# A change to a kernel

A Trainium2 kernel in raw Bass. Each change is traced through the code before it is run; then its result is given, and at the end why.

## The inputs

From the reference program:

~~~python
D_MODEL = 1024
BATCH = 1
SEQ = 512
DEPTH = 2
CHUNK = 64
EPS = 1e-6
PLE_DIM = 256
D_FF = 2816
FFN_RES = 0.5
N_EVEN = (DEPTH + 1) // 2
N_ODD = DEPTH // 2
GLA_HEADS = 4
GLA_V = D_MODEL // 2
GLA_DV = GLA_V // GLA_HEADS
GLA_QK = GLA_V // 2
GLA_DK = GLA_QK // GLA_HEADS
GLA_RANK = 16
GLA_GATE_TEMP = 16.0
LRU_WIDTH = D_MODEL // 2
LRU_BLOCKS = 8
LRU_BW = LRU_WIDTH // LRU_BLOCKS
CONV_W = 4
LRU_C = 8.0
MIX0_SPLITS = [int(c) for c in np.cumsum([GLA_QK, GLA_QK, GLA_V, GLA_V, GLA_RANK, LRU_WIDTH])]
MIX0_COLS = 2 * GLA_QK + 2 * GLA_V + GLA_RANK + 2 * LRU_WIDTH
MIX0_OUT = GLA_V + LRU_WIDTH
HG_DK = 128
HG_HEADS = D_MODEL // HG_DK
HG_DV = 128
HG_K = HG_HEADS * HG_DK
HG_V = HG_HEADS * HG_DV
MIX1_SPLITS = [HG_K, 2 * HG_K, 2 * HG_K + HG_V]
MIX1_COLS = 2 * HG_K + 2 * HG_V
MLA_HEADS = 8
QK_NOPE_DIM = 64
QK_ROPE_DIM = 32
V_HEAD_DIM = 64
Q_LORA_RANK = 256
KV_LORA_RANK = 128
QK_HEAD_DIM = QK_NOPE_DIM + QK_ROPE_DIM
D_ATTN = MLA_HEADS * V_HEAD_DIM
def setup_inputs(seed=0):
    out = dict(first_inputs(seed))
    for name, value in second_inputs(seed + 1).items():
        if name != "x":
            out[name + "_2"] = value
    return out
def setup_inputs(seed=0):
    import zlib
    import numpy as np
    out = dict(_drawn_inputs(seed))
    spreads = {}
    factors = {'ple_norm': 4.833,
     'gla_gate_bias': 3.187,
     'gla_head_norm': 2.734,
     'lru_conv_b': 2.976,
     'lru_ba': 8.0,
     'lru_bx': 8.0,
     'hgrn_lb_logits': 8.0,
     'hgrn_head_norm': 2.746,
     'norm2_w_2': 2.731,
     'b_ada_2': 3.376,
     'q_a_norm_w_2': 8.0,
     'kv_a_norm_w_2': 8.0,
     'q_nope_norm_w_2': 8.0,
     'q_pe_norm_w_2': 8.0,
     'k_nope_norm_w_2': 8.0,
     'k_pe_norm_w_2': 8.0,
     'conv_b_2': 8.0,
     'd_skip_2': 3.068,
     'ssd_norm_w_2': 4.032}
    for name, (base, spread) in spreads.items():
        noise = np.random.default_rng([zlib.crc32(name.encode()), seed]).standard_normal(out[name].shape)
        drawn = base * np.exp(spread * noise) if base else spread * noise
        out[name] = __import__('jax').numpy.asarray(drawn.astype(out[name].dtype))
    for name, factor in factors.items():
        out[name] = (out[name] * factor).astype(out[name].dtype)
    return out
~~~

## The kernel

This version passes the check below. Parts that the changes do not touch are left out, as marked.

~~~python
import numpy as np
from contextlib import ExitStack
import concourse.bass as bass
from concourse import mybir
F32 = mybir.dt.float32
F32R = mybir.dt.float32r
I32 = mybir.dt.int32
ALU = mybir.AluOpType
ACT = mybir.ActivationFunctionType
AX = mybir.AxisListType
MUL, ADD, SUB, MAX, MIN = ALU.mult, ALU.add, ALU.subtract, ALU.max, ALU.min
D, S, NF, FT, EPS = 1024, 512, 2816, 22, 1e-6
RAW, SUBS = 3, 3
class Queue:
    def __init__(self, sem):
        self.sem, self.n, self.ops, self.seen = sem, 0, [], {}
    def wait(self, *events):
        for e in events:
            if e is None:
                continue
            if isinstance(e, list):
                self.wait(*e)
                continue
            sem, v = e
            if self.seen.get(sem.name, 0) < v:
                self.seen[sem.name] = v
                self.ops.append((None, sem, v))
    def do(self, fn, *events):
        self.wait(*events)
        self.n += 1
        self.ops.append((fn, self.sem, 1))
        return self.sem, self.n
    def dma(self, fn, sem, *events):
        self.wait(*events)
        self.ops.append((fn, sem, 16))
    def quiet(self, fn):
        self.ops.append((fn, None, 0))
    def run(self, eng):
        for fn, sem, v in self.ops:
            if fn is None:
                eng.wait_ge(sem, v)
            elif sem is None:
                fn(eng)
            else:
                fn(eng).then_inc(sem, v)
class Act(Queue):
    def f(self, out, in_, func, *ev, **kw):
        return self.do(lambda e: e.activation(out, in_, func, **kw), *ev)
class Alu(Queue):
    def tt(self, out, a, b, op, *ev):
        return self.do(lambda e: e.tensor_tensor(out, a, b, op), *ev)
    def ts(self, out, a, s1, op0, *ev, s2=None, op1=None):
        if op1 is None:
            return self.do(lambda e: e.tensor_scalar(out, a, s1, None, op0), *ev)
        return self.do(lambda e: e.tensor_scalar(out, a, s1, s2, op0, op1), *ev)
    def stt(self, out, a, s, b, op0, op1, *ev):
        return self.do(lambda e: e.scalar_tensor_tensor(out=out, in0=a, scalar=s, in1=b, op0=op0, op1=op1), *ev)
    def copy(self, out, a, *ev):
        return self.do(lambda e: e.tensor_copy(out, a), *ev)
    def recip(self, out, a, *ev):
        return self.do(lambda e: e.reciprocal(out, a), *ev)
    def scan(self, out, m, a, *ev):
        return self.do(lambda e: e.tensor_tensor_scan(out, m, a, 0.0, MUL, ADD), *ev)
    def rmax(self, out, a, *ev):
        return self.do(lambda e: e.tensor_reduce(out, a, AX.X, MAX), *ev)
    def set(self, out, v, *ev):
        return self.do(lambda e: e.memset(out, v), *ev)
    def select(self, out, pattern, base, mult, op, fill, *ev):
        return self.do(lambda e: e.affine_select(out=out, in_=out, compare_op=op, fill=fill, base=base,
                                                 pattern=pattern, channel_multiplier=mult), *ev)
class Pe(Queue):
    def mms(self, items, *ev):
        self.wait(*ev)
        for it in items[:-1]:
            self.quiet(self.one(it))
        return self.do(self.one(items[-1]))
    @staticmethod
    def one(it):
        out, l, r, a, z = it
        return lambda e: e.matmul(out, l, r, start=a, stop=z, skip_group_check=True)
    def trs(self, items, *ev):
        self.wait(*ev)
        for o, i, d in items[:-1]:
            self.quiet(lambda e, o=o, i=i, d=d: e.transpose(o, i, d))
        o, i, d = items[-1]
        return self.do(lambda e: e.transpose(o, i, d))
class Bank:
    def __init__(self, ap):
        self.ap, self.free, self.busy = ap, [], False
    def rel(self, *ev):
        self.free, self.busy = list(ev), False
class Sub:
    pass
INS = ['x', 'p', 'ffn_norm', 'ffn_w1', 'ffn_w3', 'ffn_w2', 'mix_norm', 'ple_norm', 'ple_proj', 'ple_gate',
# ... lines 95 to 100 left out
STAGES = [("ffn", 0, 0), ("mix0",), ("ffn", 0, 1), ("ple", 0), ("ffn", 1, 0), ("mix1",), ("ffn", 1, 1),
          ("ple", 1), ("final",), ("mix2", 0), ("ffn2", 0), ("mix2", 1), ("ffn2", 1)]
ADA_PER_FFN = 12
def build(nc, I, out, stages):
    ctx = ExitStack()
    with ctx:
        def sem(name):
            return ctx.enter_context(nc.semaphore(name))
        off = [nc.sbuf_base + (-nc.sbuf_base) % 64]
        def sb(name, shape, dt=F32, alias=None):
            n = 4 * int(np.prod(shape[1:]))
            o = off[0] if alias is None else alias
            if alias is None:
                off[0] += n + (-n) % 32
            t = place(name, shape, dt, o)
            return t, o
        def place(name, shape, dt, o):
            return nc.alloc_sbuf_tensor_at(name, shape, dt, offset=o)
        x, _ = sb("x", [128, 8, S])
        hh, o_h = sb("hh", [128, 8, S], F32R)
        hl, o_l = sb("hl", [128, 8, S], F32R)
# ... lines 122 to 130 left out
        VT, _ = sb("VT", [128, 3 * 128])
        ident, _ = sb("ident", [128, 128])
        ones, _ = sb("ones", [128, 128])
# ... lines 134 to 136 left out
        Z = {n: sb(f"Z{n}", [128, 64])[0] for n in ("256", "128", "64", "32", "k")}
        R, _ = sb("R", [128, S])
        sq = [sb(f"sq{i}", [128, S])[0] for i in range(2)]
        acc, _ = sb("acc", [128, S])
        T1 = [sb(f"T1{i}", [128, S])[0] for i in range(2)]
        T3 = [sb(f"T3{i}", [128, S])[0] for i in range(2)]
        ada = [sb("ada", [128, 256])[0]]
        mod, _ = sb("mod", [128, 96])
        G, _ = sb("G", [128, 8])
        small, _ = sb("small", [128, 160])
        assert off[0] <= nc.sbuf_top, (off[0], nc.sbuf_top)
        psum = [ctx.enter_context(nc.psum_tensor(f"ps{i}", [128, S], F32)) for i in range(8)]
# ... lines 149 to 153 left out
        def A(i, n=1):
            return ar[:, i, :] if n == 1 else ar[:, i:i + n, :]
        def misc_dma(dst, src, *ev):
            act.dma(lambda e: e.dma_start(dst, src), s_misc, *ev)
            misc[0] += 16
            return s_misc, misc[0]
        banks = [Bank(p) for p in psum]
        turn = [0]
        def bank():
            for _ in range(8):
                b = banks[turn[0] % 8]
                turn[0] += 1
                if not b.busy:
                    b.busy = True
                    return b
            raise AssertionError("no bank")
        chunks, subs = [], []
        def chunk(key, kt, width, pieces, parts, kind="mm"):
            n = len(chunks)
            chunks.append((kt, width, pieces, len(parts)))
            for i, pt in enumerate(parts):
                subs.append((key, n, *pt, *((0, kt) if len(pt) == 2 else ()), kind, i == len(parts) - 1))
        def wide(key, W, c0, n, k0=0, kt=8):
            for c in range(0, n, 256):
                w = min(256, n - c)
                chunk(key, kt, w, [(0, W[k0:k0 + kt * 128, c0 + c:c0 + c + w])],
                      [(i, 128) for i in range(0, w, 128)])
        def tall(key, W, c0, n):
            for c in range(c0, c0 + n, 512):
                for k in range(2):
                    chunk(key, 4, 512, [(0, W[512 * k:512 * k + 512, c:c + 512])], [(0, 512, 0, 2), (0, 512, 2, 2)])
        ada_next = [0]
        def plan_ada(n):
            for _ in range(n):
                i = ada_next[0]
                if i < 48:
                    l, c = divmod(i, 24)
                    chunk(("ada", i), 8, 256, [(0, I['w_ada_2'][l][:, c * 256:c * 256 + 256])], [(0, 256)], "ada")
                    ada_next[0] += 1
        def plan_ffn(key, w1, w3, w2, with_ada):
            for j in range(11):
                wide(key, w1, j * 256, 256)
                wide(key, w3, j * 256, 256)
                if with_ada:
                    plan_ada(1)
            if with_ada:
                plan_ada(ADA_PER_FFN - 11)
            for m in range(4):
                for k0, kt in ((0, 8), (8, 8), (16, 6)):
                    wide(key, w2, m * 256, 256, k0 * 128, kt)
        for st in stages:
            if st[0] == "ffn":
                plan_ffn(st, I['ffn_w1'][st[1], st[2]], I['ffn_w3'][st[1], st[2]], I['ffn_w2'][st[1], st[2]], True)
            elif st[0] == "mix0":
                W = I['m0_w_in'][0]
                for c, n in ((1536, 128), (256, 256), (0, 256)):
                    wide(st, W, c, n)
                tall(st, W, 512, 512)
                for c in (1552, 1024, 2064):
                    wide(st, W, c, 512)
                wide(st, I['m0_w_out'][0], 0, 1024)
            elif st[0] == "mix1":
                W = I['m1_w_in'][0]
# ... lines 217 to 220 left out
                wide(st, I['m1_w_out'][0], 0, 1024)
            elif st[0] == "ple":
                wide(st, I['ple_gate'][st[1]], 0, 1024)
                chunk(st, 2, 1024, [(0, I['ple_proj'][st[1]])], [(0, 512), (512, 512)])
            elif st[0] == "mix2":
                l = st[1]
                W = I['w_in_2'][l]
                plan_ada(48 - ada_next[0])
                chunk(st, 8, 128, [(0, W[:, 384:416]), (32, W[:, 1952:1960]), (40, W[:, 416:504])], [(0, 128)])
                wide(st, W, 0, 256)
# ... lines 231 to 239 left out
            elif st[0] == "ffn2":
                l = st[1]
                W = I['w_gate_up_2'][l]
# ... lines 243 to 249 left out
        def send():
# ... lines 251 to 256 left out
            v = raw[s][:, 0:kt * width].rearrange("p (t n) -> p t n", t=kt)
            sp_q.wait(raw_free[s])
            for c, src in pieces:
                if len(src.shape) == 2:
# ... lines 261 to 274 left out
        mod_ev = [None]
        def split(limit):
            while done_subs[0] < len(subs):
                key, n, c, w, t0, tn, kind, last = subs[done_subs[0]]
                if kind == "mm" and done_subs[1] > limit:
                    return
                if kind == "ada" and consts_ready[0] is None:
                    return
                done_subs[0] += 1
                kt, width, _, _ = chunks[n]
                src = raw[n % RAW][:, 0:kt * width].rearrange("p (t n) -> p t n", t=kt)[:, t0:t0 + tn, c:c + w]
                if kind == "mm":
                    g = done_subs[1]
                    done_subs[1] += 1
                    s = g % SUBS
                    hi = wh[s][:, 0:tn * w].rearrange("p (t n) -> p t n", t=tn)
                    lo = wl[s][:, 0:tn * w].rearrange("p (t n) -> p t n", t=tn)
                    e1 = act.f(hi, src, ACT.Copy, raw_ev[n], sub_free[s])
                    e2 = dve.tt(lo, src, hi.bitcast(F32), SUB, e1)
                    t = Sub()
                    t.key, t.hi, t.lo, t.ev, t.slot, t.kt = key, hi, lo, [e1, e2], s, tn
                    ready[g] = t
                    e = [e1, e2]
                else:
                    ada_sums()
                    i = key[1]
                    a = ada[0]
                    e = dve.ts(a[:, :], src[:, 0, :], c_act[:, 0:1], MUL, raw_ev[n], ada_free[0], consts_ready[0])
                    for t in range(1, 8):
                        e = dve.stt(a[:, :], src[:, t, :], c_act[:, t:t + 1], a[:, :], MUL, ADD, e)
                    ada_wait.append((i, a, e, used[0]))
                    e = [e]
                if last:
                    raw_free[n % RAW] = e
                    send()
        def ada_sums(late=0):
            while ada_wait and ada_wait[0][3] + late <= used[0]:
                i, a, e, _ = ada_wait.pop(0)
                b = bank()
                e = pe.mms([(b.ap[:, h:h + 1], a[:, 128 * h:128 * h + 128], ones[:, 0:1], True, True)
                            for h in range(2)], e, b.free)
                ada_free[0] = [e]
                mod_ev[0] = dve.tt(mod[:, 2 * i:2 * i + 2], b.ap[:, 0:2], VT[:, vec_at["b_ada"] + 2 * i:vec_at["b_ada"] + 2 * i + 2], ADD, e)
                b.rel(mod_ev[0])
        used = [0]
        def take(key):
            g = used[0]
            used[0] += 1
            ada_sums(2)
            split(g + SUBS - 1)
            t = ready.pop(g)
            assert t.key == key, (t.key, key)
            return t
        def give(t, e):
            sub_free[t.slot] = [e]
        def three(out, w, k, cols, a_h, a_l, start, stop, tok=False):
            H, L = w.hi[:, k, cols], w.lo[:, k, cols]
            if tok:
                return [(out, a_h, L, start, False), (out, a_l, H, False, False), (out, a_h, H, False, stop)]
            return [(out, L, a_h, start, False), (out, H, a_l, False, False), (out, H, a_h, False, stop)]
        C128 = slice(0, 128)
        def product(key, ah, al, ev_k):
            w, b = take(key), bank()
            pe.wait(w.ev, b.free)
            for k in range(w.kt):
                e = pe.mms(three(b.ap[:, :], w, k, C128, ah[:, k, :], al[:, k, :], k == 0, k == w.kt - 1), ev_k[k])
            give(w, e)
            return b, e
        def product_tok(key, ah, al, ev_k):
            bs = [bank() for _ in range(4)]
            es = [None] * 4
            for q in range(4):
                w = take(key)
                pe.wait(w.ev, ev_k)
                for t, b in enumerate(bs):
                    pe.wait(b.free)
                    r = slice(128 * t, 128 * t + 128)
                    its = []
                    for j in range(2):
                        k = 2 * q + j
                        its += three(b.ap[:, :], w, j, slice(0, 512), ah[:, k, r], al[:, k, r], k == 0, k == 7, True)
                    es[t] = pe.mms(its)
                give(w, es[3])
            return list(zip(bs, es))
        z0 = pool.set(ident[:, :], 0.0)
        e_id = pool.select(ident[:, :], [[-1, 128]], 0, 1, ALU.not_equal, 1.0, z0)
        e_on = pool.set(ones[:, :], 1.0)
        t0 = pool.set(tri[:, :], 1.0)
        e_tri = pool.select(tri[:, :], [[1, 128]], 0, -1, ALU.is_ge, 0.0, t0)
        t0 = pool.set(neg[:, :], 0.0)
        e_neg = pool.select(neg[:, :], [[-1, 128]], 0, 1, ALU.is_ge, -1e30, t0)
        t0 = pool.set(perm[:, :], 0.0)
        pv = perm[:, :].rearrange("p (a b c) -> p a b c", a=4, b=2)
        t0 = pool.select(pv[:, :, 0, :], [[-32, 4], [-1, 16]], -16, 1, ALU.not_equal, -1.0, t0)
        e_perm = pool.select(pv[:, :, 1, :], [[-32, 4], [-1, 16]], 0, 1, ALU.not_equal, 1.0, t0)
        for n in Z:
            e = pool.set(Z[n][:, :], 0.0)
        e = pool.set(Z["256"][:, 32:33], 1 / 256, e)
        e = pool.set(Z["128"][:, 32:33], 1 / 128, e)
        e = pool.set(Z["k"][:, 32:33], 1 / 32, e)
        for h in range(2):
            e = pool.set(Z["64"][64 * h:64 * h + 64, 32 + h:33 + h], 1 / 64, e)
        for h in range(4):
            e_Z = e = pool.set(Z["32"][32 * h:32 * h + 32, 32 + h:33 + h], 1 / 32, e)
        c_act = small[:, 0:8]
        clam = small[:, 8:12]
        lnlb, ln1lb, onelb, dif = (small[:, 12 + 8 * i:20 + 8 * i] for i in range(4))
        acol = small[:, 44:46]
        dskip = small[:, 46:54]
        invf = small[:, 54:55]
        mhalf = small[:, 55:59]
        tk = small[:, 60:64]
        rtok = small[:, 64:68]
        t8 = [small[:, 72 + 8 * i:80 + 8 * i] for i in range(6)]
        sm = small[:, 120:160]
        e_mh = pool.set(mhalf, -0.5, e_Z)
        vec_at, rows, zr = {}, [0, 128, 256], []
        V = ar[:, 40, 0:384].rearrange("p (v n) -> p v n", v=3)
        e_v0 = pool.set(ar[:, 40, 0:384], 0.0, e_mh)
        n_vec = [0]
        def vec(name, tile, src=None, n=None, pieces=None):
            r = rows[tile]
            p = r - 128 * tile
            vec_at[name] = r
            for dst, s in pieces or [((p, p + n, 0, 128), src)]:
                if pieces:
                    dst = (p + dst[0], p + dst[1], dst[2], dst[3])
                act.dma(lambda e, d=V[dst[0]:dst[1], tile, dst[2]:dst[3]], s=s: e.dma_start(d, s), s_vec, e_v0)
                n_vec[0] += 16
            rows[tile] += n
            assert rows[tile] <= 128 * (tile + 1)
        def r128(ap, pat, **kw):
            return ap.rearrange(pat, **kw)
# ... lines 408 to 416 left out
        vec("ple_norm", 0, r128(I['ple_norm'], "l (t p) -> (l t) p", p=128), 16)
        vec("final_norm", 0, r128(I['final_norm'], "(t p) -> t p", p=128), 8)
        vec("gla_gate_bias", 0, r128(I['gla_gate_bias'], "o (t p) -> (o t) p", p=128), 2)
        vec("gla_head_norm", 0, I['gla_head_norm'], 1)
# ... lines 421 to 424 left out
        vec("hgrn_head_norm", 0, I['hgrn_head_norm'], 1)
        vec("norm1", 1, r128(I['norm1_w_2'], "l (t p) -> (l t) p", p=128), 16)
        vec("norm2", 1, r128(I['norm2_w_2'], "l (t p) -> (l t) p", p=128), 16)
        vec("b_ada", 1, r128(I['b_ada_2'], "l (t p) -> (l t) p", p=128), 96)
        vec("q_a", 2, r128(I['q_a_norm_w_2'], "l (t p) -> (l t) p", p=128), 4)
        vec("kv_a", 2, I['kv_a_norm_w_2'], 2)
        vec("conv_w", 2, r128(I['conv_w_2'], "l w (t p) -> (l w t) p", p=128), 64)
        vec("conv_b", 2, r128(I['conv_b_2'], "l (t p) -> (l t) p", p=128), 16)
        vec("ssd_norm", 2, r128(I['ssd_norm_w_2'], "l (t p) -> (l t) p", p=128), 8)
        vec("c", 2, r128(I['c_2'], "o (t p) -> (o t) p", p=128), 8)
        for name, key, w in (("q_nope", 'q_nope_norm_w_2', 64), ("q_pe", 'q_pe_norm_w_2', 32),
                             ("k_nope", 'k_nope_norm_w_2', 64), ("k_pe", 'k_pe_norm_w_2', 32)):
            vec(name, 2, n=2, pieces=[((0, 2, c, c + w), I[key]) for c in range(0, 128, w)])
        for name, key in (("dt_bias", 'dt_bias_2'), ("a_log", 'a_log_2'), ("d_skip", 'd_skip_2')):
            vec(name, 2, n=2, pieces=[((0, 2, 32, 40), I[key])])
        e_vec = (s_vec, n_vec[0])
        e_if = misc_dma(invf, I['inv_freq'].rearrange("(p o) -> p o", o=1))
        b = bank()
        e = pe.trs([(b.ap[:, 128 * i:128 * i + 128], V[:, i, :], ident[:, :]) for i in range(3)], e_vec, e_id, e_on, e_Z, e_perm, e_tri, e_neg)
        e_VT = dve.copy(VT[:, :], b.ap[:, 0:384], e)
        e_vt_pe = e
        b.rel(e_VT)
        def col(name, i=0):
            return VT[:, vec_at[name] + i:vec_at[name] + i + 1]
        def cols(name, i, n):
            return VT[:, vec_at[name] + i:vec_at[name] + i + n]
        consts_ready = [None]
        e_c = act.f(c_act, cols("c", 0, 8), ACT.Silu, e_VT)
        lam = cols("lru_lambda", 0, 4)
        a0, a1, a2, a3 = (t8[i][:, 0:4] for i in range(4))
        e = act.f(a0, lam, ACT.Abs, e_VT)
        e = act.f(a1, a0, ACT.Exp, e, scale=-1.0)
        e = act.f(a2, a1, ACT.Ln, e, bias=1.0)
        e = dve.stt(a3, lam, 0.0, a2, MIN, SUB, e, e_VT)
        e_lam = dve.ts(clam, a3, 8.0, MUL, e)
        l0, l1 = cols("hgrn_lb_logits", 0, 8), cols("hgrn_lb_logits", 8, 8)
        e = dve.tt(t8[0], l0, l1, MAX, e_lam)
        e0 = dve.tt(t8[1], l0, t8[0], SUB, e)
        e1 = dve.tt(t8[2], l1, t8[0], SUB, e)
        e0 = act.f(t8[1], t8[1], ACT.Exp, e0)
        e1 = act.f(t8[2], t8[2], ACT.Exp, e1)
# ... lines 466 to 468 left out
        e1 = dve.tt(t8[2], t8[2], t8[4], MUL, e)
        e = dve.tt(t8[3], t8[1], t8[2], ADD, e0, e1)
        e = dve.tt(t8[5], t8[3], t8[1], SUB, e)
        e1 = dve.ts(onelb, t8[5], -1.0, MUL, e, s2=1.0, op1=ADD)
        e0 = act.f(lnlb, t8[5], ACT.Ln, e)
        e1 = act.f(ln1lb, onelb, ACT.Ln, e1)
        e_lb = dve.tt(dif, ln1lb, lnlb, SUB, e0, e1)
        e = act.f(acol[32:40, :], cols("a_log", 0, 2)[32:40, :], ACT.Exp, e_VT)
        e_a = dve.ts(acol[32:40, :], acol[32:40, :], -1.0, MUL, e)
        def shares(dst, g, n, *ev):
            r = slice(32 * g, 32 * g + 32)
            return dve.copy(dst[r, 0:8 * n].rearrange("p (c n) -> p c n", n=n),
                            ident[r, 32 * g:32 * g + 8].unsqueeze(2).to_broadcast([32, 8, n]), *ev)
        e_X = shares(ar[:, 39, :], 1, 64, e_VT)
        b = bank()
        e = pe.mms([(b.ap[:, 4 * l + t:4 * l + t + 1],
                     ar[32:40, 39, 128 * t:128 * t + 128], col("d_skip", l)[32:40, :], True, True)
                    for l in range(2) for t in range(4)], e_X, b.free)
        e_X = e
        e_dsk = dve.copy(dskip, b.ap[:, 0:8], e)
        b.rel(e_dsk)
        consts_ready[0] = [e_c, e_lam, e_lb, e_a, e_dsk]
        xe, xrd = [None] * 8, [[] for _ in range(8)]
        st = {"hfree": [], "R": None, "Rrd": [], "sqf": [[], []], "accf": [], "T1f": [[], []], "T3f": [[], []],
              "afree": [e_vt_pe, e_X], "sfree": [], "hk": [None] * 8}
        for t in range(8):
            b = bank()
            e = pe.trs([(b.ap[:, 128 * k:128 * k + 128], xs_in[:, k, 128 * t:128 * t + 128], ident[:, :]) for k in range(4)],
                       (s_x, 64), b.free)
            xe[t] = act.f(x[:, t, :], b.ap[:, :], ACT.Copy, e)
            b.rel(xe[t])
            st["afree"] = [e, e_vt_pe, e_X]
        def square(t):
            if t == 0:
                e = act.f(acc[:, :], x[:, 0, :], ACT.Square, xe[0], st["accf"])
                st["acc"] = e
                return e
            i = t % 2
            e = act.f(sq[i][:, :], x[:, t, :], ACT.Square, xe[t], st["sqf"][i])
            st["acc"] = dve.tt(acc[:, :], acc[:, :], sq[i][:, :], ADD, e, st["acc"])
            st["sqf"][i] = [st["acc"]]
            return e
        def part(t, src, hi, lo, *ev):
            e1 = act.f(hi, src, ACT.Copy, *ev)
            e2 = dve.tt(lo, src, hi.bitcast(F32), SUB, e1, *ev)
            return [e1, e2]
        def norm_tile(t, gname, gi):
            g = col(gname, gi + t)
            e1 = act.f(hh[:, t, :], x[:, t, :], ACT.Copy, xe[t], st["hfree"], scale=g)
            e2 = dve.stt(hl[:, t, :], x[:, t, :], g, hh[:, t, :].bitcast(F32), MUL, SUB, e1)
            e3 = square(t)
            st["hk"][t] = [e1, e2]
            xrd[t] = [e1, e2, e3]
        def norm_end():
            b = bank()
            e = pe.mms([(b.ap[:, k:k + 1], acc[:, 128 * k:128 * k + 128], ones[:, 0:1], True, True) for k in range(4)],
                       st["acc"], b.free)
            st["accf"] = [e]
            e1 = dve.ts(tk, b.ap[:, 0:4], 1.0 / D, MUL, e, st.get("tkf"), s2=EPS, op1=ADD)
            b.rel(e1)
            e2 = pool.tt(rtok, tk, mhalf, ALU.pow, e1, e_mh, st["Rrd"])
            st["tkf"] = [e2]
            dg = sq[0][:, :].rearrange("p (b n) -> p b n", b=4)
            for k in range(4):
                e3 = dve.ts(dg[:, k, :], ident[:, :], rtok[:, k:k + 1], MUL, e2, st["sqf"][0])
            b = bank()
            e = pe.mms([(b.ap[:, 128 * k:128 * k + 128], ones[:, :], dg[:, k, :], True, True) for k in range(4)], e3, b.free)
            st["sqf"][0] = [e]
            e = act.f(R[:, :], b.ap[:, :], ACT.Copy, e, st["Rrd"])
            b.rel(e)
            st["R"] = e
            st["rtok"] = e2
            st["Rrd"] = []
        def norm_x(gname, gi):
            for t in range(8):
                norm_tile(t, gname, gi)
            norm_end()
        def modulated(nname, l, sc, sh):
            split(used[0] + SUBS - 1)
            ada_sums()
            norm_end()
            eG = dve.stt(G[:, :], mod[:, 48 * l + 8 * sc:48 * l + 8 * sc + 8], 1.0, cols(nname, 8 * l, 8), ADD, MUL,
                         mod_ev[0], st.get("Gf"))
            for t in range(8):
                i = t % 2
                e = dve.tt(T1[i][:, :], x[:, t, :], R[:, :], MUL, st["R"], st["T1f"][i], xe[t])
                e1 = act.f(T3[i][:, :], T1[i][:, :], ACT.Identity, e, eG, st["T3f"][i],
                           scale=G[:, t:t + 1], bias=mod[:, 48 * l + 8 * sh + t:48 * l + 8 * sh + t + 1])
                st["T1f"][i] = [e1]
                st["hk"][t] = part(t, T3[i][:, :], hh[:, t, :], hl[:, t, :], e1, st["hfree"])
                st["T3f"][i] = st["hk"][t]
                xrd[t] = [e]
            st["Rrd"] = [e]
            st["Gf"] = [e1]
        def after(nxt, t):
            if nxt is None:
                return
            if nxt[0] == "ffn":
                norm_tile(t, "ffn_norm", 16 * nxt[1] + 8 * nxt[2])
            elif nxt[0] in ("mix0", "mix1"):
                norm_tile(t, "mix_norm", 8 * (nxt[0] == "mix1"))
            elif nxt[0] == "ple":
                norm_tile(t, "ple_norm", 8 * nxt[1])
            else:
                xrd[t] = [square(t)]
        def deferred(nxt):
            return nxt is not None and nxt[0] in ("ffn", "mix0", "mix1", "ple")
        def enter(nxt):
            if nxt is None:
                return
            if deferred(nxt):
                norm_end()
            elif nxt[0] == "final":
                pass
            elif nxt[0] == "mix2":
                modulated("norm1", nxt[1], 1, 0)
            elif nxt[0] == "ffn2":
                modulated("norm2", nxt[1], 4, 3)
        def ffn(stage, nxt, scaled, scale, gate):
            key = stage
            wait_a = st["afree"]
            hid = [None] * FT
            for j in range(11):
                g1 = []
                for a in range(2):
                    b, e = product(key, hh, hl, st["hk"])
                    i = a
                    if scaled:
                        e = dve.tt(T1[i][:, :], b.ap[:, :], R[:, :], MUL, e, st["R"], st["T1f"][i])
                        b.rel(e)
                        e = act.f(T1[i][:, :], T1[i][:, :], ACT.Silu, e)
                    else:
                        e = act.f(T1[i][:, :], b.ap[:, :], ACT.Silu, e, st["T1f"][i])
                        b.rel(e)
                    g1.append(e)
                for a in range(2):
                    t = 2 * j + a
                    b, e = product(key, hh, hl, st["hk"])
                    i = a
                    if scaled:
                        e = dve.tt(T3[i][:, :], b.ap[:, :], R[:, :], MUL, e, st["R"], st["T3f"][i])
                        b.rel(e)
                        st["Rrd"] = [e]
                        e = dve.tt(T3[i][:, :], T3[i][:, :], T1[i][:, :], MUL, e, g1[a])
                    else:
                        e = dve.tt(T3[i][:, :], b.ap[:, :], T1[i][:, :], MUL, e, g1[a], st["T3f"][i])
                        b.rel(e)
                    st["T1f"][i] = [e]
                    hid[t] = part(t, T3[i][:, :], uh[:, t, :], ul[:, t, :], e, wait_a)
                    st["T3f"][i] = hid[t]
            st["hfree"] = [(pe.sem, pe.n)]
            for m in range(4):
                bs = [bank(), bank()]
                for k0, kt in ((0, 8), (8, 8), (16, 6)):
                    for a in range(2):
                        w = take(key)
                        pe.wait(w.ev, bs[a].free)
                        for k in range(kt):
                            e = pe.mms(three(bs[a].ap[:, :], w, k, C128, uh[:, k0 + k, :], ul[:, k0 + k, :],
                                             k0 + k == 0, k0 + k == FT - 1), hid[k0 + k])
                        give(w, e)
                        if k0 == 16:
                            t = 2 * m + a
                            xe[t] = dve.stt(x[:, t, :], bs[a].ap[:, :], gate(t) if gate else scale, x[:, t, :], MUL, ADD,
                                            e, xe[t], xrd[t])
                            bs[a].rel(xe[t])
                            after(nxt, t)
            st["afree"] = [(pe.sem, pe.n)]
            enter(nxt)
        def out_product(key, nxt, ev_k, gate=None):
            for t in range(8):
                b, e = product(key, ch, cl, ev_k)
                if gate:
                    xe[t] = dve.stt(x[:, t, :], b.ap[:, :], gate(t), x[:, t, :], MUL, ADD, e, xe[t], xrd[t])
                else:
                    xe[t] = dve.tt(x[:, t, :], b.ap[:, :], x[:, t, :], ADD, e, xe[t], xrd[t])
                b.rel(xe[t])
                after(nxt, t)
            st["afree"] = [(pe.sem, pe.n), (dve.sem, dve.n), (act.sem, act.n)]
            enter(nxt)
        def ple(stage, nxt):
# ... lines 650 to 653 left out
            for k in range(8):
# ... lines 655 to 661 left out
                if k == 3:
                    ek = []
                    for c in range(2):
                        b = bank()
                        e = pe.trs([(b.ap[:, 128 * j:128 * j + 128], praw[:, j, 128 * c:128 * c + 128], ident[:, :])
                                    for j in range(4)], e_p, b.free)
                        ek.append(part(c, b.ap[:, :], ch[:, c, :], cl[:, c, :], e, st["afree"]))
                        b.rel(ek[-1])
            st["hfree"] = [(pe.sem, pe.n)]
            for h in range(2):
                w = take(stage)
                for j in range(4):
                    t = 4 * h + j
                    b = bank()
                    its = []
                    for k in range(2):
                        its += three(b.ap[:, :], w, k, slice(128 * j, 128 * j + 128), ch[:, k, :], cl[:, k, :], k == 0, k == 1)
                    e = pe.mms(its, w.ev, b.free, ek)
                    give(w, e)
                    i = t % 2
                    e = dve.tt(T3[i][:, :], b.ap[:, :], A(16 + t), MUL, e, pe_ev[t], st["T3f"][i])
                    b.rel(e)
                    xe[t] = dve.tt(x[:, t, :], x[:, t, :], T3[i][:, :], ADD, e, xe[t], xrd[t])
                    st["T3f"][i] = [xe[t]]
                    after(nxt, t)
            st["afree"] = [(pe.sem, pe.n), (dve.sem, dve.n), (act.sem, act.n)]
            enter(nxt)
        def final(nxt):
            norm_end()
            for t in range(8):
                xe[t] = dve.stt(x[:, t, :], x[:, t, :], col("final_norm", t), R[:, :], MUL, MUL, st["R"], xe[t], xrd[t])
                st["Rrd"] = [xe[t]]
                after(nxt, t)
            enter(nxt)
        def conv(dst, src, w, b, *ev):
            e = dve.ts(dst, src, w(3), MUL, *ev, s2=b, op1=ADD)
            for s in range(1, 4):
                e = dve.stt(dst[:, s:S], src[:, 0:S - s], w(3 - s), dst[:, s:S], MUL, ADD, e)
            return e
        def row_stats(b, n, e):
            rr = sq[1]
            e1 = dve.ts(rr[0:n, :], b.ap[0:n, :], EPS, ADD, e, st["sqf"][1])
            b.rel(e1)
            e1 = act.f(rr[0:n, :], rr[0:n, :], ACT.Sqrt, e1)
            e1 = dve.recip(rr[0:n, :], rr[0:n, :], e1)
            st["sqf"][1] = [e1]
            return rr, e1
        def spread(rr, g, h, n, e, X=None):
            b = bank()
            l = ident[32 * g:32 * g + 32, 32 * g + h:32 * g + h + 1].to_broadcast([32, 128])
            if n > 1:
                l = X[32 * g:32 * g + 32, 128 // n * h:128 // n * h + 128]
            e = pe.mms([(b.ap[:, :], l, rr[32 * g:32 * g + 32, :], True, True)], e, b.free)
            st["sqf"][1] = [e]
            return b, e
        def chunk_mask(dst, n, *ev):
            e = pool.set(dst, 1.0, *ev)
            return pool.set(dst.rearrange("p (c n) -> p c n", n=n)[:, :, 0:1], 0.0, e)
        def mix0(stage, nxt):
            fr = st["afree"]
            hk = st["hk"]
            wbd = ar[:, 42:44, :].rearrange("p a (t n) -> p a t n", n=128)
            up = ar[0:16, 12, 0:256]
# ... lines 725 to 822 left out
            st["hfree"] = [(pe.sem, pe.n)]
# ... lines 824 to 875 left out
            st["hfree"] = [(pe.sem, pe.n), (dve.sem, dve.n), (act.sem, act.n)]
            st["smf"] = [(dve.sem, dve.n)]
            out_product(stage, nxt, e_cat)
        def mix1(stage, nxt):
            fr = st["afree"]
            hk = st["hk"]
# ... lines 882 to 967 left out
            st["hfree"] = [(pe.sem, pe.n)]
            st["T3f"][0] = [(pe.sem, pe.n), (dve.sem, dve.n)]
# ... lines 970 to 983 left out
            st["hfree"] = [(pe.sem, pe.n), (dve.sem, dve.n), (act.sem, act.n)]
            out_product(stage, nxt, e_cat)
        acc2 = T3[0][:, :]
        def mix2(stage, nxt):
# ... lines 988 to 996 left out
            MAGIC = 1.5 * 2.0 ** 23
# ... lines 998 to 1017 left out
            KP, QA, KA = A(38), [A(4), A(5)], A(12)
# ... lines 1019 to 1087 left out
            pend = None
            def stat(rows, zz, src, e, start, stop):
                i = stat.n % 2
                stat.n += 1
                e2 = act.f(T1[i][:, :], src, ACT.Square, e, st["T1f"][i])
                e3 = pe.mms([(bs.ap[rows:rows + 32, :], zz, T1[i][:, :], start, stop)], e2, bs.free)
                st["T1f"][i] = [e3]
                return e2, e3
# ... lines 1096 to 1137 left out
            st["hfree"] = [(pe.sem, pe.n)]
# ... lines 1139 to 1162 left out
            SC = 96.0 ** -0.5
            P = [sp[:, 4 * i:4 * i + 4, :] for i in range(2)]
            PT = [sp[:, 8 + 4 * i:12 + 4 * i, :] for i in range(2)]
# ... lines 1166 to 1237 left out
            W = [sp[:, h, :].rearrange(tok4, b=4) for h in range(8)]
# ... lines 1239 to 1283 left out
            PV = [None, A(40), A(41), A(42)]
# ... lines 1285 to 1300 left out
            for t in range(4):
# ... lines 1302 to 1304 left out
                E = sp[:, 8 + t, :]
# ... lines 1306 to 1324 left out
            st["T1f"] = [[(dve.sem, dve.n)], [(dve.sem, dve.n)]]
# ... lines 1326 to 1333 left out
            st["hfree"] = [(pe.sem, pe.n), (dve.sem, dve.n), (act.sem, act.n)]
            out_product(stage, nxt, e_cat, lambda t: mod[:, 48 * l + 16 + t:48 * l + 17 + t])
        def first(stage):
            for t in range(8):
                after(stage, t)
            enter(stage)
# ... lines 1340 to 1357 left out
        for k in range(4):
            for h in range(2):
# ... lines 1360 to 1365 left out
                sp_q.dma(lambda q, d=d, k=k, h=h: q.dma_start(od[:, k, 512 * h:512 * h + 512], d), s_out, e)
        sp_q.wait((s_out, 16 * 8), (s_misc, misc[0]))
        block = ctx.enter_context(nc.Block())
        block.sync(lambda e: sp_q.run(e))
# ... lines 1370 to 1373 left out
def kernel(**inputs):
# ... lines 1375 to 1377 left out
    inputs = dict(inputs, inv_freq=np.tile(inv.astype(np.float32), 8))
    nc = _bacc.Bacc("TRN2", target_bir_lowering=False, num_devices=1)
    arrays, aps = {}, {}
    for name in INS:
        a = np.ascontiguousarray(inputs[name])
        arrays[f"in_{name}"] = a
        aps[name] = nc.dram_tensor(f"in_{name}", a.shape, mybir.dt.from_np(a.dtype), kind="ExternalInput").ap()
    out = nc.dram_tensor("out_0", (1, S, D), F32, kind="ExternalOutput").ap()
# ... lines 1386 to 1389 left out
~~~

## The check

Each version is built for the chip and then run in the instruction-level simulator with its race detector on. The run must end, and the outputs must be finite and agree with the reference within bounds. A version can fail by a data race, a semaphore race, a deadlock, NaN or inf, wrong values, a read of memory that it has not written, or a refusal by the build. The simulator fills memory that was never written with NaN and refuses most reads of bytes that still belong to an earlier tile. The race detector takes semaphore waits and drains, with what follows from them, as order. Queue order serves between TensorE's matmuls and transposes, except in the row-tile case below; on another engine it does not order a compute instruction's write after an earlier compute instruction's read, whatever the distance. It also counts as data races, when nothing orders them, two engines on one PSUM bank and 32-partition quadrant, reads included; two matmuls from different row tiles of one tiling mode into one bank and quadrant; and two Pool instructions in which different Q7 cores both read or both write the same 16 partitions, the cores being counted from each operand's start partition. A wait on an engine's compute instruction covers its earlier compute instructions. Most reads of SBUF or PSUM bytes last written under another tensor's name are refused, padding included.

## Change 1, to the kernel above

~~~diff
--- before.py
+++ after.py
@@ -196,11 +196,11 @@
                 wide(key, w3, j * 256, 256)
                 if with_ada:
                     plan_ada(1)
-            if with_ada:
-                plan_ada(ADA_PER_FFN - 11)
             for m in range(4):
                 for k0, kt in ((0, 8), (8, 8), (16, 6)):
                     wide(key, w2, m * 256, 256, k0 * 128, kt)
+                if with_ada and m == 1:
+                    plan_ada(ADA_PER_FFN - 11)
         for st in stages:
             if st[0] == "ffn":
                 plan_ffn(st, I['ffn_w1'][st[1], st[2]], I['ffn_w3'][st[1], st[2]], I['ffn_w2'][st[1], st[2]], True)
@@ -311,17 +311,17 @@
             while ada_wait and ada_wait[0][3] + late <= used[0]:
                 i, a, e, _ = ada_wait.pop(0)
                 b = bank()
-                e = pe.mms([(b.ap[:, h:h + 1], a[:, 128 * h:128 * h + 128], ones[:, 0:1], True, True)
+                e = pe.mms([(b.ap[:, h:h + 1], a[:, 128 * h:128 * h + 128], one, True, True)
                             for h in range(2)], e, b.free)
                 ada_free[0] = [e]
                 mod_ev[0] = dve.tt(mod[:, 2 * i:2 * i + 2], b.ap[:, 0:2], VT[:, vec_at["b_ada"] + 2 * i:vec_at["b_ada"] + 2 * i + 2], ADD, e)
                 b.rel(mod_ev[0])
         used = [0]
-        def take(key):
+        def take(key, ahead=SUBS - 1):
             g = used[0]
             used[0] += 1
             ada_sums(2)
-            split(g + SUBS - 1)
+            split(g + ahead)
             t = ready.pop(g)
             assert t.key == key, (t.key, key)
             return t
@@ -333,7 +333,21 @@
                 return [(out, a_h, L, start, False), (out, a_l, H, False, False), (out, a_h, H, False, stop)]
             return [(out, L, a_h, start, False), (out, H, a_l, False, False), (out, H, a_h, False, stop)]
         C128 = slice(0, 128)
+        begun = []
+        def begin(key):
+            ws, bs = [take(key, SUBS - 1), take(key, SUBS - 2)], [bank(), bank()]
+            es = [None, None]
+            for k in range(8):
+                for i in range(2):
+                    pe.wait(ws[i].ev, bs[i].free)
+                    es[i] = pe.mms(three(bs[i].ap[:, :], ws[i], k, C128, hh[:, k, :], hl[:, k, :], k == 0, k == 7),
+                                   st["hk"][k])
+            for i in range(2):
+                give(ws[i], es[i])
+                begun.append((bs[i], es[i]))
         def product(key, ah, al, ev_k):
+            if begun:
+                return begun.pop(0)
             w, b = take(key), bank()
             pe.wait(w.ev, b.free)
             for k in range(w.kt):
@@ -358,7 +372,7 @@
             return list(zip(bs, es))
         z0 = pool.set(ident[:, :], 0.0)
         e_id = pool.select(ident[:, :], [[-1, 128]], 0, 1, ALU.not_equal, 1.0, z0)
-        e_on = pool.set(ones[:, :], 1.0)
+        e_on = pool.set(ones[:, :], 1.0 / D)
         t0 = pool.set(tri[:, :], 1.0)
         e_tri = pool.select(tri[:, :], [[1, 128]], 0, -1, ALU.is_ge, 0.0, t0)
         t0 = pool.set(neg[:, :], 0.0)
@@ -382,12 +396,15 @@
         acol = small[:, 44:46]
         dskip = small[:, 46:54]
         invf = small[:, 54:55]
-        mhalf = small[:, 55:59]
-        tk = small[:, 60:64]
+        one = small[:, 55:56]
+        mhalf = small[:, 56:60]
+        r2 = small[:, 60:64]
+        tk = small[:, 68:72]
         rtok = small[:, 64:68]
         t8 = [small[:, 72 + 8 * i:80 + 8 * i] for i in range(6)]
         sm = small[:, 120:160]
         e_mh = pool.set(mhalf, -0.5, e_Z)
+        e_mh = pool.set(one, 1.0, e_mh)
         vec_at, rows, zr = {}, [0, 128, 256], []
         V = ar[:, 40, 0:384].rearrange("p (v n) -> p v n", v=3)
         e_v0 = pool.set(ar[:, 40, 0:384], 0.0, e_mh)
@@ -440,7 +457,7 @@
         e_vec = (s_vec, n_vec[0])
         e_if = misc_dma(invf, I['inv_freq'].rearrange("(p o) -> p o", o=1))
         b = bank()
-        e = pe.trs([(b.ap[:, 128 * i:128 * i + 128], V[:, i, :], ident[:, :]) for i in range(3)], e_vec, e_id, e_on, e_Z, e_perm, e_tri, e_neg)
+        e = pe.trs([(b.ap[:, 128 * i:128 * i + 128], V[:, i, :], ident[:, :]) for i in range(3)], e_vec, e_id, e_on, e_mh, e_Z, e_perm, e_tri, e_neg)
         e_VT = dve.copy(VT[:, :], b.ap[:, 0:384], e)
         e_vt_pe = e
         b.rel(e_VT)
@@ -505,7 +522,10 @@
                 return e
             i = t % 2
             e = act.f(sq[i][:, :], x[:, t, :], ACT.Square, xe[t], st["sqf"][i])
-            st["acc"] = dve.tt(acc[:, :], acc[:, :], sq[i][:, :], ADD, e, st["acc"])
+            if t == 1:
+                st["acc"] = dve.stt(acc[:, :], acc[:, :], EPS * D / 128, sq[i][:, :], ADD, ADD, e, st["acc"])
+            else:
+                st["acc"] = dve.tt(acc[:, :], acc[:, :], sq[i][:, :], ADD, e, st["acc"])
             st["sqf"][i] = [st["acc"]]
             return e
         def part(t, src, hi, lo, *ev):
@@ -519,47 +539,50 @@
             e3 = square(t)
             st["hk"][t] = [e1, e2]
             xrd[t] = [e1, e2, e3]
+        def token_means(src, *ev):
+            b = bank()
+            return b, pe.mms([(b.ap[:, k:k + 1], src[:, 128 * k:128 * k + 128], ones[:, 0:1], True, True) for k in range(4)],
+                             b.free, *ev)
+        def along(dst, v, *ev):
+            e = dve.stt(sq[0][:, :].rearrange("p (b n) -> p b n", b=4), ident[:, :].unsqueeze(1).to_broadcast([128, 4, 128]),
+                        float(D), v.unsqueeze(2).to_broadcast([128, 4, 128]), MUL, MUL, st["sqf"][0], *ev)
+            b = bank()
+            e = pe.mms([(b.ap[:, :], ones[:, :], sq[0][:, :], True, True)], e, b.free)
+            st["sqf"][0] = [e]
+            e = act.f(dst, b.ap[:, :], ACT.Copy, e, *ev)
+            b.rel(e)
+            return e
         def norm_end():
-            b = bank()
-            e = pe.mms([(b.ap[:, k:k + 1], acc[:, 128 * k:128 * k + 128], ones[:, 0:1], True, True) for k in range(4)],
-                       st["acc"], b.free)
+            b, e = token_means(acc, st["acc"])
             st["accf"] = [e]
-            e1 = dve.ts(tk, b.ap[:, 0:4], 1.0 / D, MUL, e, st.get("tkf"), s2=EPS, op1=ADD)
-            b.rel(e1)
-            e2 = pool.tt(rtok, tk, mhalf, ALU.pow, e1, e_mh, st["Rrd"])
-            st["tkf"] = [e2]
-            dg = sq[0][:, :].rearrange("p (b n) -> p b n", b=4)
-            for k in range(4):
-                e3 = dve.ts(dg[:, k, :], ident[:, :], rtok[:, k:k + 1], MUL, e2, st["sqf"][0])
-            b = bank()
-            e = pe.mms([(b.ap[:, 128 * k:128 * k + 128], ones[:, :], dg[:, k, :], True, True) for k in range(4)], e3, b.free)
-            st["sqf"][0] = [e]
-            e = act.f(R[:, :], b.ap[:, :], ACT.Copy, e, st["Rrd"])
+            e = dve.copy(tk, b.ap[:, 0:4], e, st.get("tkf"))
             b.rel(e)
-            st["R"] = e
-            st["rtok"] = e2
-            st["Rrd"] = []
-        def norm_x(gname, gi):
+            st["rtok"] = pool.tt(rtok, tk, mhalf, ALU.pow, e, e_mh, st["Rrd"])
+            st["tkf"] = [st["rtok"]]
+            st["R"] = along(R[:, :], rtok, st["rtok"], st["Rrd"])
+            st["Rrd"] = [st["R"]]
+        def gains(nname, l, sc):
+            return dve.stt(G[:, :], mod[:, 48 * l + 8 * sc:48 * l + 8 * sc + 8], 1.0, cols(nname, 8 * l, 8), ADD, MUL,
+                           mod_ev[0], st.get("Gf"))
+        def modulated(l, sh, rr, e_rr, eG):
+            bufs = [T1[0], T1[1], T3[0], T3[1]]
+            bf = [st["T1f"][0], st["T1f"][1], st["T3f"][0], st["T3f"][1]]
+            off = 48 * l + 8 * sh
+            def low(t):
+                e2 = dve.stt(hl[:, t, :], bufs[t % 4][:, :], mod[:, off + t:off + t + 1], hh[:, t, :].bitcast(F32), ADD, SUB,
+                             st["hk"][t][0])
+                st["hk"][t] = bf[t % 4] = [st["hk"][t][0], e2]
             for t in range(8):
-                norm_tile(t, gname, gi)
-            norm_end()
-        def modulated(nname, l, sc, sh):
-            split(used[0] + SUBS - 1)
-            ada_sums()
-            norm_end()
-            eG = dve.stt(G[:, :], mod[:, 48 * l + 8 * sc:48 * l + 8 * sc + 8], 1.0, cols(nname, 8 * l, 8), ADD, MUL,
-                         mod_ev[0], st.get("Gf"))
-            for t in range(8):
-                i = t % 2
-                e = dve.tt(T1[i][:, :], x[:, t, :], R[:, :], MUL, st["R"], st["T1f"][i], xe[t])
-                e1 = act.f(T3[i][:, :], T1[i][:, :], ACT.Identity, e, eG, st["T3f"][i],
-                           scale=G[:, t:t + 1], bias=mod[:, 48 * l + 8 * sh + t:48 * l + 8 * sh + t + 1])
-                st["T1f"][i] = [e1]
-                st["hk"][t] = part(t, T3[i][:, :], hh[:, t, :], hl[:, t, :], e1, st["hfree"])
-                st["T3f"][i] = st["hk"][t]
+                e = dve.stt(bufs[t % 4][:, :], x[:, t, :], G[:, t:t + 1], rr, MUL, MUL, e_rr, eG, bf[t % 4], xe[t])
+                st["hk"][t] = [act.f(hh[:, t, :], bufs[t % 4][:, :], ACT.Identity, e, st["hfree"],
+                                     bias=mod[:, off + t:off + t + 1])]
                 xrd[t] = [e]
-            st["Rrd"] = [e]
-            st["Gf"] = [e1]
+                if t:
+                    low(t - 1)
+            low(7)
+            st["T1f"], st["T3f"] = [bf[0], bf[1]], [bf[2], bf[3]]
+            st["Gf"] = [e]
+            return e
         def after(nxt, t):
             if nxt is None:
                 return
@@ -571,19 +594,31 @@
                 norm_tile(t, "ple_norm", 8 * nxt[1])
             else:
                 xrd[t] = [square(t)]
+                if nxt[0] == "final":
+                    f = col("final_norm", t)
+                    d = T1[1 if t else 0][:, :]
+                    e = act.f(d, x[:, t, :], ACT.Square, xe[t], st["T1f"][1 if t else 0], scale=f)
+                    xrd[t].append(e)
+                    if t:
+                        e = dve.tt(T1[0][:, :], T1[0][:, :], d, ADD, e, st["acc2"])
+                        st["T1f"][1] = [e]
+                    st["acc2"] = e
         def deferred(nxt):
             return nxt is not None and nxt[0] in ("ffn", "mix0", "mix1", "ple")
         def enter(nxt):
-            if nxt is None:
+            if nxt is None or nxt[0] == "final":
                 return
             if deferred(nxt):
+                begin(nxt)
                 norm_end()
-            elif nxt[0] == "final":
-                pass
-            elif nxt[0] == "mix2":
-                modulated("norm1", nxt[1], 1, 0)
-            elif nxt[0] == "ffn2":
-                modulated("norm2", nxt[1], 4, 3)
+                return
+            split(used[0] + SUBS - 1)
+            ada_sums()
+            nname, sc, sh = ("norm1", 1, 0) if nxt[0] == "mix2" else ("norm2", 4, 3)
+            eG = gains(nname, nxt[1], sc)
+            norm_end()
+            st["Rrd"] = [modulated(nxt[1], sh, R[:, :], st["R"], eG)]
+            begin(nxt)
         def ffn(stage, nxt, scaled, scale, gate):
             key = stage
             wait_a = st["afree"]
@@ -688,11 +723,28 @@
             enter(nxt)
         def final(nxt):
             norm_end()
+            f = cols("final_norm", 0, 8)
+            if nxt:
+                split(used[0] + SUBS - 1)
+                ada_sums()
+                eG = gains("norm1", nxt[1], 1)
+                eG = dve.tt(G[:, :], G[:, :], f, MUL, eG)
+                b, e = token_means(T1[0], st["acc2"])
+                st["T1f"][0] = [e]
+                e1 = dve.tt(r2, rtok, rtok, MUL, st["rtok"], st.get("r2f"))
+                e1 = dve.tt(r2, r2, b.ap[:, 0:4], MUL, e1, e)
+                b.rel(e1)
+                e1 = dve.ts(r2, r2, EPS, ADD, e1)
+                e1 = pool.tt(r2, r2, mhalf, ALU.pow, e1)
+                e1 = dve.tt(r2, r2, rtok, MUL, e1)
+                e1 = along(sq[1][:, :], r2, e1, st["sqf"][1])
+                st["r2f"] = [e1]
+                st["sqf"][1] = [modulated(nxt[1], 0, sq[1][:, :], e1, eG)]
             for t in range(8):
-                xe[t] = dve.stt(x[:, t, :], x[:, t, :], col("final_norm", t), R[:, :], MUL, MUL, st["R"], xe[t], xrd[t])
-                st["Rrd"] = [xe[t]]
-                after(nxt, t)
-            enter(nxt)
+                xe[t] = dve.stt(x[:, t, :], x[:, t, :], f[:, t:t + 1], R[:, :], MUL, MUL, st["R"], xe[t], xrd[t])
+            st["Rrd"] = [xe[7]]
+            if nxt:
+                begin(nxt)
         def conv(dst, src, w, b, *ev):
             e = dve.ts(dst, src, w(3), MUL, *ev, s2=b, op1=ADD)
             for s in range(1, 4):
~~~

### Trace

1. Hunks in order.
- Plan: the twelfth ada chunk of each ffn moves from after the eleventh pair to after `m == 1` of the w2 chunks.
- `ada_sums`: right operand becomes `one`. `take` gains `ahead`.
- `begin`/`begun`: two subs, two banks, 48 matmuls on `hh`/`hl`, popped later by `product`.
- `ones` is filled with 1/D. `small` columns: `one` 55, `mhalf` 56:60, `r2` 60:64, `rtok` 64:68, `tk` 68:72.
- A second `e_mh`; the first transposes also wait for it.
- `square`: EPS is folded in at t == 1. `token_means`, `along`, `gains` are new; `norm_end` and `modulated` are rewritten; `norm_x` goes.
- `after`, `enter`, `final`: second norm computed ahead, from `T1[0]`, `r2`, `sq[1]`.

2. Columns of `small`. `invf` is 54, `one` 55, `mhalf` 56..59, `r2` 60..63, `rtok` 64..67, `tk` 68..71, `t8[0]` from 72. The printed names are disjoint. `one` is written by `pool.set(one, 1.0, e_mh)`, and the PE waits for that `e_mh` before its first transposes, so a later `ada_sums` matmul reads written bytes. DVE reads of `ident` follow `e_VT`, whose producer waited for `e_id`.

3. Is the scale with `ones` = 1/D right? `token_means` gives sum(acc)/1024. At t = 1, `EPS * D / 128` is added per partition; 128 partitions sum to EPS·D, and division by D leaves EPS. So `tk` is mean + EPS, and `rtok` its power -0.5. In `along`, sq[p,b,n] = ident[p,n]·1024·v[p,b]; the matmul with 1/1024 gives v[n,b] at column 128b+n. Values agree with the removed `dg` form. Any use of `ones` in the left-out lines cannot be judged.

4. Operands of `along`. in0 is `ident` with a middle step of 0, in1 is `v` with a last step of 0, both SBUF from partition 0, with an immediate scalar. Output is [128,4,128] over 512 columns. The matmul is 512 fp32 columns, exactly one 2 KiB bank, as the Trainium skill's PSUM page allows. Waits: the stt has `st["sqf"][0]` and `*ev` (rtok's Pool event, `Rrd`); the copy to R waits for the PE and again for `*ev`. The removed waits on `Rrd` are all carried.

5. Does `rtok` lose a guard? Next time the Pool write waits for `st["Rrd"]`, now initially `[st["R"]]`. R's copy follows the matmul, which follows the stt that read rtok. Where `ffn` or `modulated` replaces `Rrd`, the DVE event is later than that stt. `tk` has `tkf`. Covered on the printed paths.

6. `begin` and weight slots, SUBS = 3. Say g = 30: the first take calls `split(32)`; sub 32 goes to slot 2, last held by sub 29, which was given. The second take is g = 31 with ahead 1, so `split(32)` again: nothing. With ahead 2, sub 33 would have claimed slot 0 before sub 30 was given; that is avoided. After both gives, the next take is 32 and `split(34)` fills slots 0 and 1 with waits on the real events. In `enter` and `final`, `split(used[0] + SUBS - 1)` is also `split(32)`, safe for the same reason.

7. Shapes in `begin`. It needs two subs with kt 8 and width 128. For ffn, `wide(w1, 256)` gives two. For mix0, the 128-wide chunk and then the first half of the 256. For ple, 1024 from `ple_gate`. For mix2, the 128-wide `chunk`, then `wide(W, 0, 256)`. These fit. The chunks of mix1 and ffn2, and the bodies that pop the results in mix0, mix1, ple and mix2, are partly left out. In `ffn` the first two `product` calls are w1 with a = 0, 1 and pop in the right order.

8. Can the PE block? In the deferred case `begin` waits for `st["hk"][0..7]`, queued on ACT and DVE by `norm_tile` before `enter`. Weight events are queued inside `take`. Norm matmuls follow and wait for `acc`, also queued already. No DVE or ACT instruction in front needs a later PE event. Each of the two banks has its own start at k == 0, so alternating groups do not clear each other's bits. Both stay `busy`; `norm_end` takes others.

9. Ada order. Each ffn plans 11 + 1, four of them give 48. The moved chunk comes midway through w2, so it is split before the stage's last takes. The single `ada[0]` has `ada_free`, and `ada_sums()` runs before each new one. `final` calls `split` and `ada_sums()` before `gains`, which waits for `mod_ev[0]`; that DVE event covers the earlier columns.

10. `modulated`, buffers by t % 4. t = 0: DVE writes `T1[0]` after `bf[0]`; ACT writes `hh` after that and `hfree`. t = 1: stt to `T1[1]`, then `low(0)` after ACT's event; it reads `T1[0]` and `hh[0]`. t = 4: stt to `T1[0]` waits for `bf[0]`, set by `low(0)` at t = 1 to [ACT, DVE]. t = 7: stt, `low(6)`, then `low(7)`. Is `hl` written without `hfree`? `low` waits for the ACT event, which itself waited for `hfree`, so the order follows. ACT's read of `mod` follows an stt that waited for `eG`, which waited for `mod_ev`.

11. `after` towards final. t = 0: ACT writes `T1[0]` under `T1f[0]`. t = 1..7: ACT writes `T1[1]` under `T1f[1]`, DVE adds it into `T1[0]`, and sets `T1f[1]`. Does ple overwrite `T1[0]` meanwhile? Its printed second loop uses only `T3`. `token_means(T1[0], st["acc2"])` reads after the last add, and `T1f[0]` becomes that PE event before `modulated` writes the buffer.

12. Algebra in `final`: r2 = rtok²·mean((x f)²) + EPS, power -0.5, times rtok; `G` is multiplied by f. So x·G·f·rtok·r is the second norm of the final-normed x. The chain passes `e1` each time, `b` is released after its only reader, and the Pool's `mhalf` was waited for in `norm_end`. `sq[1]` is written after `sqf[1]` (the t = 7 add).

13. x overwritten in `final`: `xrd[t]` was replaced by `modulated`'s stt only, dropping ACT's two squares. That stt waited for `e_rr`, an ACT copy issued after all the squares; a wait on it covers them. The in-place stt waits for `xrd[t]`, so the suspicion closes. `Rrd` = [xe[7]] covers all reads of R. `Gf` is the last reader of `G`.

14. Weighing: no printed line gives a fault. The riskiest access is `begin`'s early use of weight slots, closed by `take(key, SUBS - 2)`; next is the dropped `xrd`, closed by `e_rr`. What remains is in left-out lines: other users of `ones`, the chunks of mix1 and ffn2, and the first products of mix0, mix1, ple and mix2. The forecast is a pass.

Verdict before the run: it passes the check (chance of passing: 79 in 100).

### Result

The version passed the check.

## Why change 1 passed

A near version was refused by the build:

~~~text
ValueError: I-9851 (InstTensorTensor): ins[0], tensor 'ps4', is in PSUM, which the Pool engine (nc.gpsimd) cannot read or write, and the compiler refuses it. Issue this instruction on nc.vector or nc.scalar, or give it a tensor in SBUF
  line 1417, in build: block.gpsimd(lambda e: pool.run(e))
  line 1417, in <lambda>: block.gpsimd(lambda e: pool.run(e))
  line 45, in run: fn(eng).then_inc(sem, v)
  line 51, in <lambda>: return self.do(lambda e: e.tensor_tensor(out, a, b, op), *ev)
~~~

From that version to this one (the hunks that bear on the fault; 2 others are left out):

~~~diff
--- before.py
+++ after.py
@@ -398,5 +398,7 @@
         invf = small[:, 54:55]
         one = small[:, 55:56]
-        mhalf = small[:, 56:57]
+        mhalf = small[:, 56:60]
+        r2 = small[:, 60:64]
+        tk = small[:, 68:72]
         rtok = small[:, 64:68]
         t8 = [small[:, 72 + 8 * i:80 + 8 * i] for i in range(6)]
@@ -538,20 +540,26 @@
             st["hk"][t] = [e1, e2]
             xrd[t] = [e1, e2, e3]
-        def inverse_root(out, b, *ev):
-            n = out.shape[1]
-            e = pool.tt(out, b.ap[:, 0:n], mhalf.to_broadcast([128, n]), ALU.pow, *ev)
+        def token_means(src, *ev):
+            b = bank()
+            return b, pe.mms([(b.ap[:, k:k + 1], src[:, 128 * k:128 * k + 128], ones[:, 0:1], True, True) for k in range(4)],
+                             b.free, *ev)
+        def along(dst, v, *ev):
+            e = dve.stt(sq[0][:, :].rearrange("p (b n) -> p b n", b=4), ident[:, :].unsqueeze(1).to_broadcast([128, 4, 128]),
+                        float(D), v.unsqueeze(2).to_broadcast([128, 4, 128]), MUL, MUL, st["sqf"][0], *ev)
+            b = bank()
+            e = pe.mms([(b.ap[:, :], ones[:, :], sq[0][:, :], True, True)], e, b.free)
+            st["sqf"][0] = [e]
+            e = act.f(dst, b.ap[:, :], ACT.Copy, e, *ev)
             b.rel(e)
             return e
-        def norm_end(tok=False):
-            b = bank()
-            e = pe.mms([(b.ap[:, :], ones[:, :], acc[:, :], True, True)], st["acc"], b.free)
-            st["R"] = inverse_root(R[:, :], b, e, st["Rrd"])
-            if tok:
-                b = bank()
-                e = pe.mms([(b.ap[:, k:k + 1], acc[:, 128 * k:128 * k + 128], ones[:, 0:1], True, True) for k in range(4)],
-                           b.free)
-                st["rtok"] = inverse_root(rtok, b, e, st["Rrd"])
+        def norm_end():
+            b, e = token_means(acc, st["acc"])
             st["accf"] = [e]
-            st["Rrd"] = []
+            e = dve.copy(tk, b.ap[:, 0:4], e, st.get("tkf"))
+            b.rel(e)
+            st["rtok"] = pool.tt(rtok, tk, mhalf, ALU.pow, e, e_mh, st["Rrd"])
+            st["tkf"] = [st["rtok"]]
+            st["R"] = along(R[:, :], rtok, st["rtok"], st["Rrd"])
+            st["Rrd"] = [st["R"]]
         def gains(nname, l, sc):
             return dve.stt(G[:, :], mod[:, 48 * l + 8 * sc:48 * l + 8 * sc + 8], 1.0, cols(nname, 8 * l, 8), ADD, MUL,
~~~

The place most easily broken is the new token norm, where matmul sums in PSUM must reach Pool's `ALU.pow`. `norm_end` stages them: `e = dve.copy(tk, b.ap[:, 0:4], e, st.get("tkf"))`, and only then `pool.tt(rtok, tk, mhalf, ALU.pow, e, e_mh, st["Rrd"])`, so all three Pool operands lie in `small`, in SBUF. `final` does likewise: DVE multiplies `b.ap[:, 0:4]` into `r2` before `pool.tt(r2, r2, mhalf, ALU.pow, e1)`.

The near version's `inverse_root` issued `pool.tt(out, b.ap[:, 0:n], mhalf.to_broadcast([128, n]), ALU.pow, *ev)`. Its `ins[0]` is a bank, which the build refuses as tensor 'ps4' for I-9851. The same helper served both R and `rtok`; the message does not say which call, likely the first, for R. The rule is in the message and also in the Trainium skill's PSUM page: GpSimd cannot touch PSUM.

The kernel before the change obeyed it by `dve.ts(tk, b.ap[:, 0:4], ...)`. Since Pool now makes only four values per partition, `along` spreads them through PE and an ACT copy, both of which may use PSUM.

On a chip. No chip run of this version is shown, and a pass in the simulator leaves that open.

The trace in hindsight. The forecast of a pass came from steps 3 to 6 and 8 to 13, which closed values, slots, buffers and dropped waits. The decisive operand check was missed: step 4 tests the operands of `along`, step 12 the Pool `mhalf` wait, but no step says that `pool.tt` reads `tk` from SBUF rather than the bank. Step 14 ranks `begin` as riskiest; the near run points to the Pool input instead. Recounted: 8·2·3 = 48 matmuls; slots 29, 32 → 2; 33 → 0; 34 → 1. Steps 3, 7 and 14 left open other users of `ones`, the chunks of mix1 and ffn2, and the first products of mix0, mix1, ple and mix2; the pass settles these for the checker.

To carry over. When a change moves a power or other elementwise step on matmul sums to or around Pool, check that each Pool operand is an SBUF tensor, with a DVE or ACT instruction taking the sums out of the PSUM bank first.
